# A change to a kernel

A Trainium2 kernel in raw Bass. Each change is traced through the code before it is run; then its result is given, and at the end why.

## The inputs

From the reference program:

~~~python
D_MODEL = 1024
BATCH = 1
SEQ = 512
DEPTH = 2
N_MIXERS = 2
N_REC_LAYERS = (DEPTH + 1) // 2
N_ATT_LAYERS = DEPTH // 2
EPS = 1e-6
D_RNN = D_MODEL
RG_BLOCKS = 4
RG_BW = D_RNN // RG_BLOCKS
CONV_W = 4
RG_C = 8.0
H_ATT = 16
D_QK = 64
D_V = 64
D_LAT = 128
H_IDX = 8
D_IDX = 64
TOPK_MAX = 256
Q_BLOCK = 128
ATT_SCALE = D_QK ** -0.5
IDX_W_SCALE = (H_IDX ** -0.5) * (D_IDX ** -0.5)
ATT_IN_SPLITS = [H_ATT * D_QK,
                 H_ATT * D_QK + D_LAT,
                 H_ATT * D_QK + D_LAT + H_IDX * D_IDX,
                 H_ATT * D_QK + D_LAT + H_IDX * D_IDX + D_IDX]
ATT_IN_DIM = ATT_IN_SPLITS[-1] + H_IDX
NUM_BUCKETS = 32
MAX_DISTANCE = 128
MAX_EXACT = NUM_BUCKETS // 2
D_FF = 4 * D_MODEL
DEPTH_2 = 1
GLA_HEADS = 4
GLA_KEY_DIM = D_MODEL // 2
GLA_VALUE_DIM = D_MODEL
GLA_HEAD_K = GLA_KEY_DIM // GLA_HEADS
GLA_HEAD_V = GLA_VALUE_DIM // GLA_HEADS
GATE_RANK = 16
GATE_NORMALIZER = 16.0
CHUNK = 64
POOL_GROUPS = 4
POOL_WIDTH = D_MODEL // 2
def setup_inputs(seed=0):
    out = dict(first_inputs(seed))
    for name, value in second_inputs(seed + 1).items():
        if name != "x":
            out[name + "_2"] = value
    return out
def setup_inputs(seed=0):
    import zlib
    import numpy as np
    out = dict(_drawn_inputs(seed))
    spreads = {}
    factors = {'rec_b_a': 8.0,
     'rec_b_x': 8.0,
     'att_kv_norm_g': 8.0,
     'rel_bias': 2.812,
     'b_decay_fwd_2': 4.916,
     'b_decay_bwd_2': 4.915,
     'gla_norm_2': 3.555,
     'pool_scale_2': 2.723,
     'norm_ffn_2': 2.672}
    for name, (base, spread) in spreads.items():
        noise = np.random.default_rng([zlib.crc32(name.encode()), seed]).standard_normal(out[name].shape)
        drawn = base * np.exp(spread * noise) if base else spread * noise
        out[name] = __import__('jax').numpy.asarray(drawn.astype(out[name].dtype))
    for name, factor in factors.items():
        out[name] = (out[name] * factor).astype(out[name].dtype)
    return out
~~~

## The kernel

This version passes the check below. Parts that the changes do not touch are left out, as marked.

~~~python
import concourse.bass as bass
from concourse import mybir
from contextlib import ExitStack
import numpy as np
F = mybir.dt.float32
R = mybir.dt.float32r
BF = mybir.dt.bfloat16
U32 = mybir.dt.uint32
ALU = mybir.AluOpType
ACT = mybir.ActivationFunctionType
KB = 1024
S = 512
FG = [(0, 8), (8, 8), (16, 6)]
class Ring:
    def __init__(self, banks, filled, emptied):
        self.banks, self.filled, self.emptied, self.slot = banks, filled, emptied, {}
    def add(self, *labels):
        for label in labels:
            assert label not in self.slot, label
            self.slot[label] = len(self.slot)
# ... lines 21 to 23 left out
    def bank(self, label):
        return self.banks[self.place(label)[0]]
# ... lines 26 to 28 left out
    def full(self, label):
        b, k = self.place(label)
        return self.filled[b], k + 1
    def free(self, label):
        b, k = self.place(label)
        return self.emptied[b], k + 1
    def put(self, label):
        return self.filled[self.place(label)[0]], 1
    def take(self, label):
        return self.emptied[self.place(label)[0]], 1
class Steps:
    def __init__(self, sem):
        self.sem, self.n = sem, 0
    def inc(self):
        self.n += 1
        return self.sem, 1
# ... lines 45 to 57 left out
def program(nc, I, out, scratch):
    ctx = ExitStack()
    def sem(name):
        return ctx.enter_context(nc.semaphore(name))
# ... lines 62 to 73 left out
    X = at("X", o_x, [128, 8, S])
    Ahi = at("Ahi", o_ahi, [128, 8, S], R)
    Alo = at("Alo", o_alo, [128, 8, S], R)
    stage = [at("stage", o_stage + i * 8 * KB, [128, 8, 256]) for i in range(2)]
    whi = [at("whi", o_whi + i * 8 * KB, [128, 8, 256], R) for i in range(2)]
    wlo = [at("wlo", o_wlo + i * 8 * KB, [128, 8, 256], R) for i in range(2)]
# ... lines 80 to 92 left out
    def f32(ap):
        return ap.bitcast(F)
    ident = const("ident", [128, 128])
    identb = const("identb", [128, 128], BF)
    ones = const("ones", [128, 128])
    onesc = const("onesc", [128, 1])
    epsc = const("epsc", [128, 1])
    cols0 = const("cols0", [128, 16])
    cols1 = const("cols1", [128, 128])
    cols2 = const("cols2", [128, 64])
    maskf = const("maskf", [128, 128])
    maskb = const("maskb", [128, 128])
    half = const("half", [128, 16])
    spl = const("spl", [128, 24])
    gnh = const("gnh", [128, 8])
    rtok = const("rtok", [128, 4])
    negb = const("negb", [128, 8])
    gfm = const("gfm", [128, 8])
    oss = const("oss", [128, 8])
    dec = at("dec", o_const + 4 * KB + 512, [128, 2, 8])
    banks = [ctx.enter_context(nc.psum_tensor(f"bank{i}", [128, 512], F)) for i in range(8)]
    ring = Ring(banks[:6], [sem(f"s_full{i}") for i in range(6)], [sem(f"s_free{i}") for i in range(6)])
# ... lines 115 to 128 left out
    r1, r2, nr1, nr2 = {}, {}, 0, 0
# ... lines 130 to 136 left out
    def c0(l, c):
        return cols0[:, 8 * l + c:8 * l + c + 1]
    def c1(name, i=0, n=1):
        return cols1[:, r1[name] + i:r1[name] + i + n]
    def c2(name, i=0, n=1):
        return cols2[:, r2[name] + i:r2[name] + i + n]
    units, u_of, u_end, on_pool = [], {}, {}, set()
    def wpiece(ap, k0, nk, n0, n, dst=0):
        return (slice(0, nk), slice(dst, dst + n), ap[k0 * 128:(k0 + nk) * 128, n0:n0 + n].rearrange("(k p) n -> p k n", p=128))
    def unit(label, *pieces):
        u_of[label] = len(units)
# ... lines 148 to 182 left out
    for label, n0 in ((("Q", 0), Q0), (("K", 0), K0), (("V", 0), V0), (("V", 1), V0 + 256), (("Q", 1), Q0 + 256), (("R", 0), R0),
                      (("K", 1), K0 + 256), (("R", 1), R0 + 256), (("GA", 0), GA0), (("V", 2), V0 + 512), (("R", 2), R0 + 512),
                      (("GA", 1), GA0 + 256), (("V", 3), V0 + 768), (("R", 3), R0 + 768), (("GA", 2), GA0 + 512), (("GA", 3), GA0 + 768)):
# ... lines 186 to 188 left out
    panels(("ya",), I["w_branch_gla_2"][0, :, :], 0, 1024)
    panels(("wo2",), I["w_out_2"][0, :, :], 0, 1024)
    plan_ffn(0)
    for g in range(3):
        if g < 2:
            plan_ffn(g + 1)
# ... lines 195 to 200 stand in the diff
        loaded[u % 2] += 16 * len(pieces)
        t_load.append(loaded[u % 2])
    def blocks(name, n, hook=()):
        for m in range(n):
            ring.add((*name, m))
            if m % 2 == 1 or m == n - 1:
                u_end[(*name, m // 2)] = (*name, m)
            if m == 1:
                ring.add(*hook)
    def pair(unit_label, *labels):
        ring.add(*labels)
        u_end[unit_label] = labels[-1]
    dot_groups = [[("dot", j, h) for h in range(i, i + 4)] for j in (1, 2, 3, 0) for i in (0, 4)]
    def ring_mlp(l):
        blocks(("up", l, 0), 8, [("root", l)])
        for g in range(4):
# ... lines 217 to 224 stand in the diff
    blocks(("gate",), 8)
    blocks(("ro",), 8)
    ring_mlp(0)
    pair("ckw", "c", "kw")
    ring.add("root_a")
    ring.add(("qi", 0), ("qi", 1), "wit", "cn", *dot_groups[0])
    u_end["qi", 0] = ("qi", 1)
    pair(("qi", 1), ("qi", 2), ("qi", 3))
    ring.add(*dot_groups[1], ("gv", 0), ("gv", 1))
    for m in range(8):
# ... lines 235 to 237 left out
        u_end["q", m // 2] = ("q", m)
# ... lines 239 to 257 left out
    for h in range(4):
# ... lines 259 to 268 left out
        u_end[between] = ("r", 1) if h == 0 else ("gz", 2 * (h - 1) + 1)
# ... lines 270 to 273 left out
        elif h < 3:
# ... lines 275 to 277 left out
    blocks(("gb",), 8)
    blocks(("u",), 4)
    for m in range(4):
        ring.add(("ya", m))
        u_end["ya", m // 2] = ("ya", m)
    ring.add(*[("pb", c) for c in range(8)])
    for m in range(4, 8):
        ring.add(("ya", m))
        u_end["ya", m // 2] = ("ya", m)
    blocks(("wo2",), 8)
    def ring_ffn(g):
        for j in range(0, FG[g][1], 2):
            pair(("fg", g, j), ("fg", g, j), ("fg", g, j + 1))
            if g == 0 and j == 0:
                ring.add("root_f")
            pair(("fu", g, j), ("fu", g, j), ("fu", g, j + 1))
    ring_ffn(0)
# ... lines 295 to 302 stand in the diff
    CONST = {name: i + 1 for i, name in enumerate(["ident0", "identb0", "ones", "onesc", "eps", "ident", "identb",
                                                   "maskf0", "maskb0", "maskf1", "masks", "maskb1", "maskb2"])}
    s_ahi, s_alo = sem("s_ahi"), sem("s_alo")
    FILL = {"rec": 0, "mlp0": 8, "att": 16, "mlp1": 24, "gla": 32, "ffn": 40}
    s_sq = sem("s_sq")
    SQ = {"mlp0": 0, "att": 8, "mlp1": 16, "ffn": 24, "out": 32}
    s_rstd = sem("s_rstd")
    RSTD = {"mlp0": 1, "att": 2, "mlp1": 3, "gla": 4, "ffn": 5}
    s_dve, s_act = sem("s_dve_steps"), sem("s_act_steps")
    s_ssq, s_diag, s_vec = sem("s_ssq"), sem("s_diag"), sem("s_vec")
    s_xc, s_xch, s_xcl, s_spl, s_spl2 = sem("s_xc"), sem("s_xch"), sem("s_xcl"), sem("s_spl"), sem("s_spl2")
    s_v, s_dec, s_a2, s_w1, s_r, s_ux, s_scan = (sem(n) for n in ("s_v", "s_dec", "s_a2", "s_w1", "s_r", "s_ux", "s_scan"))
    s_gelu, s_tap = sem("s_gelu"), sem("s_tap")
    s_mix, s_yh, s_yl = sem("s_mix"), sem("s_yh"), sem("s_yl")
    s_q, s_hhi, s_hlo = sem("s_q"), sem("s_hhi"), sem("s_hlo")
    s_uk, s_uv, s_sc, s_oh, s_kk = (sem(n) for n in ("s_uk", "s_uv", "s_sc", "s_oh", "s_kk"))
    s_g = [sem(f"s_g{i}") for i in range(2)]
    s_kkd, s_csq, s_c = (sem(n) for n in ("s_kkd", "s_csq", "s_c"))
    s_pen, s_found = [sem(f"s_pen{j}") for j in range(4)], sem("s_found")
    s_sco = [sem(f"s_sco{j}") for j in range(4)]
    s_rel, s_relp, s_relw = sem("s_rel"), sem("s_relp"), sem("s_relw")
    s_exp, s_rec, s_p, s_pv = (sem(n) for n in ("s_exp", "s_rec", "s_p", "s_pv"))
    s_osh, s_osl = sem("s_osh"), sem("s_osl")
    s_tsa, s_tsp = sem("s_tsa"), sem("s_tsp")
    s_wd, s_wp, s_ic, s_cm = sem("s_wd"), sem("s_wp"), sem("s_ic"), sem("s_cm")
    s_std, s_var, s_x2, s_sz = sem("s_std"), sem("s_var"), sem("s_x2"), sem("s_sz")
    s_abs, s_ln, s_cum, s_ex, s_ke, s_qe, s_xl, s_exl, s_kd = (sem(n) for n in (
        "s_abs", "s_ln", "s_cum", "s_ex", "s_ke", "s_qe", "s_xl", "s_exl", "s_kd"))
    s_st, s_o, s_osq, s_gno, s_gns, s_on, s_o2h, s_o2l = (sem(n) for n in ("s_st", "s_o", "s_osq", "s_gno", "s_gns", "s_on", "s_o2h", "s_o2l"))
# ... lines 332 to 338 stand in the diff
    diag = pool("diag", 20, [128, 4, 128])
    ssq = pool("ssq", 22, [128, 8])
    NT = 94
    sqt, sqa, std, rstd = (pool(n, NT + 2 * i, [128, S]) for i, n in enumerate(("sqt", "sqa", "std", "rstd")))
    gt = [pool("gt", 102 + 2 * i, [128, S]) for i in range(2)]
# ... lines 344 to 351 left out
    Hhi = [pool("Hhi", 32 * i, [128, 8, S], R) for i in range(2)]
    Hlo = [pool("Hlo", 16 + 32 * i, [128, 8, S], R) for i in range(2)]
# ... lines 354 to 380 left out
    sqb, sqt2 = gt
# ... lines 382 to 406 left out
    Y = at("Y", o_ahi, [128, 8, S])
    YT = pool("YT", 64, [128, 4, 1024])
# ... lines 409 to 437 left out
    def sync_program(e):
        def load(u):
            s = u % 2
            if u >= 2:
                e.wait_ge(s_lo[s], u // 2)
            if u == u_of["wo", 2]:
# ... lines 444 to 459 stand in the diff
            e.wait_ge(s_out[j], 16)
        e.wait_ge(s_sc, 16)
    def gpsimd_program(e):
        def lo(u):
            s = u % 2
            nk, n = whole(u)
            e.wait_ge(s_hi, u + 1)
            e.tensor_tensor(lo_of(u)[:, 0:nk, 0:n], stage[s][:, 0:nk, 0:n], f32(hi_of(u)[:, 0:nk, 0:n]), ALU.subtract).then_inc(s_lo[s], 1)
        def square(fill, m, ready):
            n = SQ[fill] + m
            e.wait_ge(*ready)
            if m == 0:
                e.tensor_tensor(sqa[:, :], X[:, m, :], X[:, m, :], ALU.mult).then_inc(s_sq, 1)
            else:
                e.wait_ge(s_sq, n)
                e.tensor_tensor(sqt[:, :], X[:, m, :], X[:, m, :], ALU.mult).then_inc(s_pstep, 1)
                pstep[0] += 1
                e.wait_ge(s_pstep, pstep[0])
                e.tensor_tensor(sqa[:, :], sqa[:, :], sqt[:, :], ALU.add).then_inc(s_sq, 1)
        pstep = [0]
        e.memset(ident[:, :], 0.0).then_inc(s_const, 1)
        e.memset(identb[:, :], 0.0).then_inc(s_const, 1)
        e.memset(ones[:, :], 1.0).then_inc(s_const, 1)
        e.memset(onesc[:, :], 1.0).then_inc(s_const, 1)
        e.memset(epsc[:, :], 1e-6).then_inc(s_const, 1)
# ... lines 485 to 490 left out
        e.dma_start(rows0[:, :], I["norm_mix_g"].rearrange("l (c p) -> (l c) p", p=128)).then_inc(s_v0, 16)
# ... lines 492 to 509 left out
        def relu_squared(l):
            for n in range(32):
                e.wait_ge(*ring.free(("up", l, n // 8, n % 8)))
                if n > 3 or l:
                    e.wait_ge(s_hlo, 32 * l + n - 3)
# ... lines 515 to 520 left out
        e.dma_start(w_uk[:, :, :], I["att_w_uk"][0, :, :, :].rearrange("(c a) d l -> (a d) c l", a=2)).then_inc(s_uk, 16)
        e.dma_start(rb[:, :], I["rel_bias"]).then_inc(s_oh, 16)
        e.dma_start(oh[:, :], I["onehot"]).then_inc(s_oh, 16)
# ... lines 524 to 529 left out
        e.dma_start(w_uv[:, :, :], I["att_w_uv"][0, :, :, :].rearrange("h c v -> c h v")).then_inc(s_uv, 16)
# ... lines 531 to 534 left out
        def add_score(j, h):
            nk = (j + 1) * 128
# ... lines 537 to 540 left out
            e.tensor_tensor(wsl, wsl, rel[h % 4][:, 0:nk], ALU.add).then_inc(s_relp, 1)
# ... lines 542 to 598 left out
        e.dma_start(wdec[0:16, :], I["w_decay_up_fwd_2"][0, :, :]).then_inc(s_wd, 16)
        e.dma_start(wdec[80:96, :], I["w_decay_up_bwd_2"][0, :, :]).then_inc(s_wd, 16)
# ... lines 601 to 616 left out
        e.dma_start(w_pool[:, :, :], I["w_pool_group_2"][0, :, :, :].rearrange("g p n -> p g n")).then_inc(s_wp, 16)
        for m in range(4):
            if m:
                e.wait_ge(s_po, m)
            e.dma_start(invc[:, :], I["invcount"][m:m + 1, :].broadcast_to([128, S])).then_inc(s_ic, 16)
# ... lines 622 to 628 left out
            square("ffn", m, ring.free(("wo2", m)))
        for g in range(3):
            for j in range(FG[g][1]):
                n = fcount[g, j]
                e.wait_ge(*ring.free(("fu", g, j)))
# ... lines 634 to 640 stand in the diff
            sem_, n = ring.before(label)
            if n:
                e.wait_ge(sem_, n)
            return ring.bank(label)
        def take_unit(label):
            u = u_of[label]
            e.wait_ge(s_lo[u % 2], u // 2 + 1)
            return u
        def three(ps, hi, lo, rh, rl, first, last):
            e.matmul(ps, hi, rh, start=first, stop=False)
            e.matmul(ps, hi, rl, start=False, stop=False)
            return e.matmul(ps, lo, rh, start=False, stop=last)
        def product(label, s, c0_, hi, lo, nk=8, k0=0, ka=0, width=128, ready=None, n0=0):
            ps = begin(label)
            for k in range(nk):
                if ready is not None:
                    e.wait_ge(ready, n0 + ka + k + 1)
                i = three(ps[0:width, :], hi_of(s)[:, k0 + k, c0_:c0_ + width], lo_of(s)[:, k0 + k, c0_:c0_ + width],
                          hi[:, ka + k, :], lo[:, ka + k, :], k == 0, k == nk - 1)
# ... lines 660 to 669 stand in the diff
                    hook()
        def transposes(label, parts, ident_=ident):
            ps = begin(label)
            for i, part in enumerate(parts):
                t = e.transpose(ps[:, i * 128:(i + 1) * 128], part, ident_[:, :])
            t.then_inc(*ring.put(label))
        def root(label, fill):
            ps = begin(label)
# ... lines 678 to 690 stand in the diff
            for j in range(4):
                t = e.matmul(ps[:, j * 128:(j + 1) * 128], ones[:, :], diag[:, j, :], start=True, stop=True)
            t.then_inc(*ring.put("root_x"))
            ps = begin("v1")
            e.wait_ge(s_v1, 16 * len(small1))
            e.transpose(ps[:, 0:nr1], rows1[0:nr1, :], ident[0:nr1, 0:nr1]).then_inc(*ring.put("v1"))
# ... lines 697 to 703 stand in the diff
            for g in range(2):
                for j in range(2):
                    product(("ga", n, g, j), s, j * 128, XCh, XCl, nk=2, k0=(n % 2) * 4 + g * 2, ka=2 * n, ready=s_xcl if g == 0 and j == 0 else None)
        gemm(("gate",), 8, Ahi, Alo, None, 0)
        for half in range(2):
            for m in range(4):
                if half == 0 and m % 2 == 0:
                    s = take_unit(("ro", m // 2))
                s = u_of["ro", m // 2]
                ps = ring.bank(("ro", m)) if half else begin(("ro", m))
                for k in range(4 * half, 4 * half + 4):
                    if m == 0:
                        e.wait_ge(s_yl, k + 1)
                    i = three(ps[:, :], hi_of(s)[:, k, m % 2 * 128:m % 2 * 128 + 128], lo_of(s)[:, k, m % 2 * 128:m % 2 * 128 + 128],
                              YSh[:, k, :], YSl[:, k, :], k == 0, k == 7)
                if half:
                    i.then_inc(*ring.put(("ro", m)))
        gemm(("ro",), 4, YSh, YSl, None, 0, first=4)
        def mlp(l):
            gemm(("up", l, 0), 8, Ahi, Alo, s_alo, FILL[f"mlp{l}"], hook=lambda: root(("root", l), f"mlp{l}"))
            for g in range(4):
                if g < 3:
                    gemm(("up", l, g + 1), 8, Ahi, Alo, None, 0)
                gemm(("dn", l, g), 8, Hhi[g % 2], Hlo[g % 2], s_hlo, 32 * l + 8 * g)
# ... lines 728 to 735 left out
        ps = begin("wit")
# ... lines 737 to 739 left out
        t.then_inc(*ring.put("wit"))
        ps = begin("cn")
        e.wait_ge(s_csq, 1)
        e.matmul(ps[:, :], ones[:, :], cvar[:, :], start=True, stop=True).then_inc(*ring.put("cn"))
        def dots_of(group):
            for label in group:
                _, j, h = label
                nk, p0 = (j + 1) * 128, (h % 2) * 64
                ps = begin(label)
                e.wait_ge(*ring.free(("qi", h // 2)))
                e.matmul(ps[:, 0:nk], qi[p0:p0 + 64, h // 2, j * 128:(j + 1) * 128], kk[p0:p0 + 64, 0:nk],
                         start=True, stop=True).then_inc(*ring.put(label))
# ... lines 752 to 758 left out
        for i in range(2):
            ps = begin(("gv", i))
            e.matmul(ps[0:16, 0:320], rb[:, :], oh[:, i * 320:(i + 1) * 320], start=True, stop=True).then_inc(*ring.put(("gv", i)))
# ... lines 762 to 774 left out
        for c in range(8):
            ps = begin(("K", c))
            e.matmul(ps[:, :], ukT[:, c, :], cT[:, :], start=True, stop=True).then_inc(*ring.put(("K", c)))
        def values_of(j, i):
# ... lines 779 to 781 left out
            e.matmul(ps[:, :], cT[:, j * 128:(j + 1) * 128], w_uv[:, 8 * i:8 * i + 8, :].rearrange("p h v -> p (h v)"),
                     start=True, stop=True).then_inc(*ring.put(("val", j, i)))
        def logits(t):
            j = tiles[2 * t][0]
            nk = (j + 1) * 128
# ... lines 787 to 796 left out
            for i in (2 * t, 2 * t + 1):
                e.matmul(ring.bank(("s", i))[:, 0:nk], identb[:, :], pen[:, wk_off[j]:wk_off[j] + nk], start=False, stop=True).then_inc(*ring.put(("s", i)))
# ... lines 799 to 851 left out
        ps = begin("ss")
        e.wait_ge(s_tsp, 14)
        e.matmul(ps[:, :], ones[:, :], sqa[:, :], start=True, stop=True).then_inc(*ring.put("ss"))
        ps = begin("ss2")
# ... lines 856 to 859 left out
        ps = begin("rt")
# ... lines 861 to 880 left out
        def scores(h):
            for d in range(2):
# ... lines 883 to 887 left out
                t.then_inc(*ring.put(("sc", h, d)))
# ... lines 889 to 891 left out
        def states(h, g):
            for d in range(2):
# ... lines 894 to 897 left out
                for par in range(2):
# ... lines 899 to 902 left out
                    t.then_inc(*ring.put(("kv", h, g, d, par)))
# ... lines 904 to 952 left out
        s = take_unit(("GA", 3))
        product(("gz", 6), s, 0, Ahi, Alo)
        product(("gz", 7), s, 128, Ahi, Alo)
        turn_outputs(3)
        gemm(("gb",), 8, Ahi, Alo, None, 0)
        gemm(("u",), 4, Ahi, Alo, None, 0)
        gemm(("ya",), 4, O2h, O2l, s_o2l, 0)
        e.wait_ge(s_wp, 16)
        for c in range(8):
            ps = begin(("pb", c))
            e.wait_ge(s_po, c // 2 + 1)
            e.matmul(ps[:, :], w_pool[:, c // 2, (c % 2) * 128:(c % 2 + 1) * 128], pooled[:, c // 2, :], start=True, stop=True).then_inc(*ring.put(("pb", c)))
        gemm(("ya",), 4, O2h, O2l, None, 0, first=4)
        gemm(("wo2",), 8, MGh, MGl, s_mgl, 0)
        def ffn_up(g):
            for j in range(0, FG[g][1], 2):
                s = take_unit(("fg", g, j))
                product(("fg", g, j), s, 0, Ahi, Alo, ready=s_alo if g == 0 and j == 0 else None, n0=FILL["ffn"])
                product(("fg", g, j + 1), s, 128, Ahi, Alo)
                if g == 0 and j == 0:
                    root("root_f", "ffn")
                s = take_unit(("fu", g, j))
# ... lines 975 to 999 stand in the diff
            s = u % 2
            nk, n = whole(u)
            e.wait_ge(s_w[s], t_load[u])
            if u >= 2:
                e.wait_ge(*ring.full(ends[u - 2]))
            e.activation(hi_of(u)[:, 0:nk, 0:n], stage[s][:, 0:nk, 0:n], ACT.Copy).then_inc(s_hi, 1)
        def scaled_hi(m, gc):
            e.activation(Ahi[:, m, :], X[:, m, :], ACT.Identity, scale=gc).then_inc(s_ahi, 1)
# ... lines 1008 to 1025 stand in the diff
        for j in range(4):
            if j:
                e.wait_ge(s_ssq, j)
            e.activation(xsq[:, :], xtok[:, j, :], ACT.Square, accum_out=ssq[:, j:j + 1]).then_inc(s_ssq, 1)
        e.wait_ge(s_ssq, 4)
        e.wait_ge(s_const, CONST["eps"])
        e.activation(ssq[:, 4:8], ssq[:, 0:4], ACT.Sqrt, bias=epsc[:, 0:1], scale=1.0 / 1024).then_inc(s_ssq, 1)
        hi(2)
        def first_tap(m):
            e.wait_ge(*ring.free(("xr", m)))
            e.activation(XC[:, m, :], pads[m % 3][:, 0:S], ACT.Identity, scale=c1("convw", m), bias=c1("convb", m)).then_inc(s_tap, 1)
        e.wait_ge(*ring.free("v1"))
        e.activation(spl[:, 16:24], c1("lam", 0, 8), ACT.Abs).then_inc(s_spl, 1)
        e.wait_ge(s_spl, 1)
        e.activation(spl[:, 16:24], spl[:, 16:24], ACT.Exp, scale=-1.0).then_inc(s_spl, 1)
# ... lines 1041 to 1043 left out
        for m in range(8):
# ... lines 1045 to 1049 left out
            e.activation(XCh[:, m, :], XC[:, m, :], ACT.Copy).then_inc(s_xch, 1)
        def gates(n):
            for g in range(2):
                for j in range(2):
                    c, label = 2 * n + j, ("ga", n, g, j)
                    e.wait_ge(*ring.full(label))
                    if g == 0:
                        e.activation(TR[:, c, :], ring.bank(label)[:, :], ACT.Tanh, bias=half[:, c:c + 1], scale=0.5).then_inc(*ring.take(label))
                    else:
                        if c > 1:
                            e.wait_ge(s_v, c - 1)
                        e.activation(tmp[c % 2][:, :], ring.bank(label)[:, :], ACT.Tanh, bias=half[:, 8 + c:9 + c], scale=0.5).then_inc(*ring.take(label))
        def decay(c):
# ... lines 1063 to 1065 left out
            e.activation(tmp[2 + c % 2][:, :], TR[:, c, :], ACT.Tanh, bias=spl[:, 8 + c:9 + c], scale=spl[:, 8 + c:9 + c]).then_inc(s_dec, 1)
            e.wait_ge(s_dec, 2 * c + 1)
            e.activation(TR[:, c, :], TR[:, c, :], ACT.Exp, bias=spl[:, c:c + 1], scale=spl[:, c:c + 1]).then_inc(s_dec, 1)
# ... lines 1069 to 1071 left out
        def y_high(c):
            e.wait_ge(s_mix, c + 1)
            e.activation(YSh[:, c, :], XC[:, c, :], ACT.Copy).then_inc(s_yh, 1)
# ... lines 1075 to 1087 left out
        for c in range(8):
            e.wait_ge(s_w1, c + 1)
            e.activation(U[:, c, :], U[:, c, :], ACT.Sqrt, scale=0.25).then_inc(s_r, 1)
# ... lines 1091 to 1146 left out
        def weighted(group):
            for n, label in enumerate(group):
                _, j, h = label
                nk = (j + 1) * 128
# ... lines 1151 to 1302 left out
        def out_hi(h):
            for c in (2 * h, 2 * h + 1):
                e.wait_ge(*ring.free(("on", h, c - 2 * h)))
                e.activation(O2h[:, c, :], QK[:, c, :], ACT.Copy).then_inc(s_o2h, 1)
# ... lines 1307 to 1343 left out
        for what, m in product_order(8):
            if what == "w" and m:
                hi(u_of["gb", m] + 1)
            if what == "e":
                e.wait_ge(*ring.free(("gb", m)))
                e.activation(M[:, m, :], rr[m % 2][:, :], ACT.Tanh, scale=0.5).then_inc(s_m, 1)
# ... lines 1350 to 1353 left out
        for c in range(8):
            e.wait_ge(*ring.free(("pb", c)))
            e.activation(M[:, c, :], M[:, c, :], ACT.Identity, scale=c2("psc", c)).then_inc(s_m2, 1)
        def merged(m):
            e.wait_ge(s_mg, m + 1)
            e.activation(MGh[:, m, :], TA[:, m, :], ACT.Copy, scale=0.5).then_inc(s_mgh, 1)
# ... lines 1360 to 1372 left out
        def ffn_up(g):
            for j in range(0, FG[g][1], 2):
                hi(u_of["fg", g, j] + 1)
                if g == 0 and j == 0:
                    std_of("root_f", 1024)
                for i in range(2):
                    n = fcount[g, j + i]
                    e.wait_ge(*ring.free(("fg", g, j + i)))
                    e.activation(ft[n % 4][:, :], fg[n % 4][:, :], ACT.Tanh, scale=0.5).then_inc(s_ft, 1)
                hi(u_of["fu", g, j] + 1)
                for i in range(2):
                    n = fcount[g, j + i]
                    e.wait_ge(s_fu, n + 1)
                    if j + i == 0 and g:
                        e.wait_ge(*(ring.full(("wo2", 7)) if g < 2 else ring.full(("fd", 0, 7))))
                    e.activation(Hhi[g % 2][:, j + i, :], fu[n % 4][:, :], ACT.Copy).then_inc(s_hhi, 1)
        ffn_up(0)
        for g in range(3):
            if g < 2:
                ffn_up(g + 1)
            for what, m in product_order(8):
                if what == "w" and u_of["fd", g, m] + 1 < len(units):
                    hi(u_of["fd", g, m] + 1)
                if what == "e" and g == 2:
                    e.wait_ge(*ring.free(("fd", g, m)))
# ... lines 1398 to 1403 stand in the diff
        for j in range(4):
            label = ("y", 1, j)
            e.wait_ge(*ring.full(label))
            e.activation(YT[:, j, 512:1024], ring.bank(label)[:, :], ACT.Copy, scale=rtok[:, j:j + 1]).then_inc(*ring.take(label))
    def vector_program(e):
        st = Steps(s_dve)
        def lo(u):
# ... lines 1411 to 1413 left out
            nk, n = whole(u)
            e.wait_ge(s_hi, u + 1)
            e.tensor_tensor(lo_of(u)[:, 0:nk, 0:n], stage[s][:, 0:nk, 0:n], f32(hi_of(u)[:, 0:nk, 0:n]), ALU.subtract).then_inc(s_lo[s], 1)
        def scaled_lo(fill, m, gc):
            e.wait_ge(s_ahi, FILL[fill] + m + 1)
            e.scalar_tensor_tensor(Alo[:, m, :], X[:, m, :], gc, f32(Ahi[:, m, :]), ALU.mult, ALU.subtract).then_inc(s_alo, 1)
        def add_x(label, m):
            e.wait_ge(*ring.full(label))
            e.tensor_tensor(X[:, m, :], X[:, m, :], ring.bank(label)[:, :], ALU.add).then_inc(*ring.take(label))
        def scale_out(dst, label):
            e.wait_ge(*ring.full(label))
            e.tensor_tensor(dst, ring.bank(label)[0:dst.shape[0], :], rstd[0:dst.shape[0], :], ALU.mult).then_inc(*ring.take(label))
        def root(label, fill):
# ... lines 1427 to 1445 stand in the diff
        e.reciprocal(ssq[:, 0:4], ssq[:, 4:8]).then_inc(*st.inc())
        e.wait_ge(*st.now())
        e.wait_ge(s_const, CONST["ident"])
        for j in range(4):
            e.tensor_scalar(diag[:, j, :], ident[:, :], ssq[:, j:j + 1], None, ALU.mult).then_inc(s_diag, 1)
        e.wait_ge(*ring.full("root_x"))
        e.tensor_copy(rstd[:, :], ring.bank("root_x")[:, :]).then_inc(*ring.take("root_x"))
        e.wait_ge(*ring.full("v1"))
        e.tensor_copy(cols1[:, 0:nr1], ring.bank("v1")[:, 0:nr1]).then_inc(*ring.take("v1"))
        e.wait_ge(*ring.full("v2"))
        e.tensor_copy(cols2[:, 0:nr2], ring.bank("v2")[:, 0:nr2]).then_inc(*ring.take("v2"))
        e.wait_ge(*ring.free("v1"))
        e.tensor_scalar(half[:, 0:16], cols1[:, r1["b_a"]:r1["b_a"] + 16], 0.5, None, ALU.mult).then_inc(s_vec, 1)
        e.wait_ge(*ring.free("v2"))
        e.tensor_scalar(gnh[:, :], c2("gln", 0, 8), 0.5, None, ALU.mult).then_inc(s_vec, 1)
        e.tensor_copy(negb[:, :], c2("bdf", 0, 8)).then_inc(s_vec, 1)
        def xc_low(m):
            e.wait_ge(s_xch, m + 1)
            e.tensor_tensor(XCl[:, m, :], XC[:, m, :], f32(XCh[:, m, :]), ALU.subtract).then_inc(s_xcl, 1)
        e.wait_ge(*ring.full(("x", 3, 1)))
        e.wait_ge(*ring.free("root_x"))
        def shifted(m):
            if m > 2:
                e.wait_ge(s_xc, m - 2)
            scale_out(pads[m % 3][:, 3:3 + S], ("xr", m))
        lo(1)
        shifted(0)
        for m in range(8):
            p, x = pads[m % 3], XC[:, m, :]
            if m < 7:
                shifted(m + 1)
            if m:
                xc_low(m - 1)
            if m == 2:
                e.tensor_scalar(spl[:, 0:8], c1("lam", 0, 8), 0.0, None, ALU.min).then_inc(*st.inc())
                e.wait_ge(*st.now())
                e.wait_ge(s_spl, 3)
                e.tensor_tensor(spl[:, 16:24], spl[:, 16:24], spl[:, 0:8], ALU.subtract).then_inc(*st.inc())
                e.wait_ge(*st.now())
                e.tensor_scalar(spl[:, 8:16], spl[:, 16:24], 4.0, None, ALU.mult).then_inc(s_spl2, 1)
                e.tensor_scalar(spl[:, 0:8], spl[:, 16:24], -4.0, None, ALU.mult).then_inc(s_spl2, 1)
            e.wait_ge(*ring.free(("xr", m)))
            e.wait_ge(s_tap, m + 1)
            for k in range(1, 4):
                i = e.scalar_tensor_tensor(x, p[:, k:k + S], c1("convw", 8 * k + m), x, ALU.mult, ALU.add)
                i.then_inc(*(st.inc() if k < 3 else (s_xc, 1)))
                if k < 3:
                    e.wait_ge(*st.now())
# ... lines 1494 to 1520 left out
        def y_low(*blocks_):
            for c in blocks_:
                e.wait_ge(s_yh, c + 1)
                e.tensor_tensor(YSl[:, c, :], XC[:, c, :], f32(YSh[:, c, :]), ALU.subtract).then_inc(s_yl, 1)
# ... lines 1525 to 1622 left out
        def score(j, h):
            nk = (j + 1) * 128
# ... lines 1625 to 1638 left out
        def rounds():
            for j in (1, 2, 3):
                nk = (j + 1) * 128
# ... lines 1642 to 1658 left out
        def soften(i):
            j, h = tiles[i]
            nk = (j + 1) * 128
# ... lines 1662 to 1880 left out
        for what, m in product_order(4):
            if what == "w":
                lo(u_of["u", m] + 1)
            if what == "e":
# ... lines 1885 to 1888 left out
                while n < 2 << m:
                    dst = us[0] if src is not us[0] else us[1]
                    e.tensor_tensor(dst[:, 8:16 + S], src[:, 8:16 + S], src[:, 8 + n:16 + S + n], ALU.add).then_inc(*st.inc())
                    e.wait_ge(*st.now())
# ... lines 1893 to 1895 left out
                e.tensor_tensor(pooled[:, m, :], src[:, s0:s0 + S], invc[:, :], ALU.mult).then_inc(*st.inc())
                e.wait_ge(*st.now())
                e.tensor_tensor(pooled[:, m, :], pooled[:, m, :], up[:, W:W + S], ALU.subtract).then_inc(s_po, 1)
        def branch(m):
# ... lines 1900 to 1902 left out
            e.scalar_tensor_tensor(TA[:, m, :], TA[:, m, :], 1.0, ring.bank(label)[:, :], ALU.add, ALU.mult).then_inc(*ring.take(label))
        def merged_lo(m):
            e.wait_ge(s_mgh, m + 1)
            e.scalar_tensor_tensor(MGl[:, m, :], TA[:, m, :], 0.5, f32(MGh[:, m, :]), ALU.mult, ALU.subtract).then_inc(s_mgl, 1)
# ... lines 1907 to 1910 left out
        for c in range(8):
# ... lines 1912 to 1914 left out
            e.scalar_tensor_tensor(M[:, c, :], M[:, c, :], 1.0, ring.bank(label)[:, :], ALU.add, ALU.mult).then_inc(*ring.take(label))
# ... lines 1916 to 1930 left out
        def ffn_up(g):
            for j in range(0, FG[g][1], 2):
                lo(u_of["fg", g, j] + 1)
                if g == 0 and j == 0:
                    root("root_f", "ffn")
                    e.wait_ge(*ring.full(("wo2", 7)))
                for i in range(2):
                    n = fcount[g, j + i]
                    if n > 3:
                        e.wait_ge(s_hlo, 64 + n - 3)
                    scale_out(fg[n % 4][:, :], ("fg", g, j + i))
                    e.wait_ge(s_ft, n + 1)
                    e.scalar_tensor_tensor(fg[n % 4][:, :], ft[n % 4][:, :], 1.0, fg[n % 4][:, :], ALU.add, ALU.mult).then_inc(s_fgate, 1)
                lo(u_of["fu", g, j] + 1)
                for i in range(2):
                    n, label = fcount[g, j + i], ("fu", g, j + i)
                    e.wait_ge(*ring.full(label))
                    e.scalar_tensor_tensor(fu[n % 4][:, :], ring.bank(label)[:, :], 0.5, rstd[:, :], ALU.mult, ALU.mult).then_inc(*ring.take(label))
                    e.wait_ge(s_hhi, 64 + n + 1)
                    e.tensor_tensor(Hlo[g % 2][:, j + i, :], fu[n % 4][:, :], f32(Hhi[g % 2][:, j + i, :]), ALU.subtract).then_inc(s_hlo, 1)
        ffn_up(0)
        for g in range(3):
            if g < 2:
                ffn_up(g + 1)
            for what, m in product_order(8):
                if what == "w" and u_of["fd", g, m] + 1 < len(units):
# ... lines 1957 to 1969 stand in the diff
    tensor_program(nc.tensor)
    scalar_program(nc.scalar)
    vector_program(nc.vector)
    ctx.close()
# ... lines 1974 to 2006 left out
~~~

## The check

Each version is built for the chip and then run in the instruction-level simulator with its race detector on. The run must end, and the outputs must be finite and agree with the reference within bounds. A version can fail by a data race, a semaphore race, a deadlock, NaN or inf, wrong values, a read of memory that it has not written, or a refusal by the build. The simulator fills memory that was never written with NaN and refuses most reads of bytes that still belong to an earlier tile.

## Change 1, to the kernel above

~~~diff
--- before.py
+++ after.py
@@ -195,6 +195,7 @@
         panels(("fd", g), fout, 0, 1024, *FG[g])
     s_w = [sem("s_load0"), sem("s_load1")]
     s_load_a, s_hi_a, s_lo_a = sem("s_load_a"), sem("s_hi_a"), sem("s_lo_a")
+    s_ahi_a, s_alo_a = sem("s_ahi_a"), sem("s_alo_a")
     s_hi, s_lo = sem("s_hi"), [sem("s_lo0"), sem("s_lo1")]
     loaded, t_load = [0, 0], []
     for u, pieces in enumerate(units):
@@ -217,8 +218,10 @@
             if g < 3:
                 blocks(("up", l, g + 1), 8)
             blocks(("dn", l, g), 8)
-    ring.add(*[("x", j, g) for j in range(4) for g in range(2)], "v0")
-    blocks(("xr",), 8, ["root_x", "v1", "v2"])
+    ring.add(("x", 0, 0), ("x", 0, 1), "v0", ("x", 1, 0), ("x", 1, 1), ("x", 2, 0), ("x", 2, 1), ("xr", 0), ("x", 3, 0), ("x", 3, 1), ("xr", 1),
+             "root_x", "v1", "v2", *[("xr", m) for m in range(2, 8)])
+    for m in range(4):
+        u_end["xr", m] = ("xr", 2 * m + 1)
     for n in range(4):
         ring.add(*[("ga", n, g, j) for g in range(2) for j in range(2)])
         u_end["ga", n // 2 * 2] = ("ga", n, 1, 1)
@@ -295,8 +298,10 @@
     for g in range(3):
         if g < 2:
             ring_ffn(g + 1)
-        blocks(("fd", g), 8)
-    ring.add(*[("y", 0, j) for j in range(4)], "rt2", *[("y", 1, j) for j in range(4)])
+            blocks(("fd", g), 8)
+    blocks(("fd", 2), 7)
+    ring.add(*[("y", 0, j) for j in range(4)], ("fd", 2, 7), *[("y", 1, j) for j in range(4)], "rt2")
+    u_end["fd", 2, 3] = ("fd", 2, 7)
     ends = [u_end[label] for label, u in sorted(u_of.items(), key=lambda x: x[1])]
     s_v0, s_v1, s_v2, s_xin = sem("s_v0"), sem("s_v1"), sem("s_v2"), [sem(f"s_xin{b}") for b in range(4)]
     s_const = sem("s_const")
@@ -332,7 +337,7 @@
     s_rth, s_sr, s_ta, s_m, s_uz, s_po = (sem(n) for n in ("s_rth", "s_sr", "s_ta", "s_m", "s_uz", "s_po"))
     s_m2, s_mg, s_mgh, s_mgl = (sem(n) for n in ("s_m2", "s_mg", "s_mgh", "s_mgl"))
     s_ft, s_fgate, s_fu = sem("s_ft"), sem("s_fgate"), sem("s_fu")
-    s_y, s_rtok = sem("s_y"), sem("s_rtok")
+    s_y, s_rtok, s_sq7, s_yt = sem("s_y"), sem("s_rtok"), sem("s_sq7"), sem("s_yt")
     s_out = [sem(f"s_out{j}") for j in range(4)]
     xtok = pool("xtok", 0, [128, 4, 1024])
     xsq = pool("xsq", 16, [128, 1024])
@@ -444,16 +449,17 @@
                 e.wait_ge(*ring.full(("t", 63)))
             for k, n, src in units[u]:
                 e.dma_start(stage[s][:, k, n], src).then_inc(s_w[s], 16)
+        xin = I["x"].rearrange("o (b p) n -> p (o b) n", p=128)
+        e.dma_start(xtok[:, 0, :], xin[:, 0, :]).then_inc(s_xin[0], 16)
         e.dma_start(stage[0][:, :, 0:128], units[0][0][2][:, :, 0:128]).then_inc(s_load_a, 16)
-        xin = I["x"].rearrange("o (b p) n -> p (o b) n", p=128)
-        for b in range(4):
+        for b in range(1, 4):
             e.dma_start(xtok[:, b, :], xin[:, b, :]).then_inc(s_xin[b], 16)
         e.dma_start(stage[0][:, :, 128:256], units[0][0][2][:, :, 128:256]).then_inc(s_w[0], 16)
         for u in range(1, len(units)):
             load(u)
         oview = out.rearrange("o (b p) n -> p (o b) n", p=128)
         for j in range(4):
-            e.wait_ge(*ring.free(("y", 0, j)))
+            e.wait_ge(s_yt, j + 1)
             e.wait_ge(*ring.free(("y", 1, j)))
             e.dma_start(oview[:, j, :], YT[:, j, :]).then_inc(s_out[j], 16)
         for j in range(4):
@@ -634,7 +640,7 @@
                 e.wait_ge(s_fgate, n + 1)
                 e.tensor_tensor(fu[n % 4][:, :], fu[n % 4][:, :], fg[n % 4][:, :], ALU.mult).then_inc(s_fu, 1)
         e.wait_ge(*ring.free("root_f"))
-        for m in range(8):
+        for m in range(7):
             square("out", m, ring.free(("fd", 2, m)))
     def tensor_program(e):
         def begin(label):
@@ -660,10 +666,7 @@
             i.then_inc(*ring.put(label))
         def gemm(name, n, hi, lo, ready, n0, nk=8, hook=None, first=0):
             for m in range(first, first + n):
-                if name == ("xr",) and m == 0:
-                    s = 0
-                    e.wait_ge(s_lo_a, 1)
-                elif m % 2 == 0 or name == ("xr",) and m == 1:
+                if m % 2 == 0:
                     s = take_unit((*name, m // 2))
                 product((*name, m), s, m % 2 * 128, hi, lo, nk=nk, ready=ready if m == first else None, n0=n0)
                 if m == 1 and hook:
@@ -678,13 +681,16 @@
             e.wait_ge(s_sq, SQ[fill] + 8)
             e.matmul(ps[:, :], ones[:, :], sqa[:, :], start=True, stop=True).then_inc(*ring.put(label))
         e.wait_ge(s_const, CONST["ident"])
-        for j in range(4):
+        def turn_x(j):
             e.wait_ge(s_xin[j], 16)
             for g in range(2):
                 transposes(("x", j, g), [xtok[:, j, (4 * g + c) * 128:(4 * g + c + 1) * 128] for c in range(4)])
+        turn_x(0)
         e.wait_ge(s_v0, 16)
         ps = begin("v0")
         e.transpose(ps[:, 0:16], rows0[:, :], ident[0:16, 0:16]).then_inc(*ring.put("v0"))
+        turn_x(1)
+        turn_x(2)
         def first_root():
             ps = begin("root_x")
             e.wait_ge(s_diag, 4)
@@ -697,7 +703,25 @@
             ps = begin("v2")
             e.wait_ge(s_v2, 16 * len(small2))
             e.transpose(ps[:, 0:nr2], rows2[0:nr2, :], ident[0:nr2, 0:nr2]).then_inc(*ring.put("v2"))
-        gemm(("xr",), 8, Ahi, Alo, s_alo, FILL["rec"], hook=first_root)
+        def first_product(m, half):
+            cols = slice(256 * half, 256 * half + 256)
+            ps = ring.bank(("xr", m)) if half else begin(("xr", m))
+            for k in range(8):
+                if m == 0:
+                    e.wait_ge(s_alo if half else s_alo_a, k + 1)
+                i = three(ps[:, cols], whi[0][:, k, m * 128:(m + 1) * 128], wlo[0][:, k, m * 128:(m + 1) * 128], Ahi[:, k, cols], Alo[:, k, cols], k == 0, k == 7)
+                if m == 0 and half == 0 and k == 3:
+                    turn_x(3)
+            if half:
+                i.then_inc(*ring.put(("xr", m)))
+        e.wait_ge(s_lo_a, 1)
+        first_product(0, 0)
+        first_product(0, 1)
+        take_unit(("xr", 0))
+        first_product(1, 0)
+        first_product(1, 1)
+        first_root()
+        gemm(("xr",), 6, Ahi, Alo, None, 0, first=2)
         for n in range(4):
             if n % 2 == 0:
                 s = take_unit(("ga", n))
@@ -975,25 +999,32 @@
                 product(("fu", g, j), s, 0, Ahi, Alo)
                 product(("fu", g, j + 1), s, 128, Ahi, Alo)
         ffn_up(0)
-        for g in range(3):
-            if g < 2:
-                ffn_up(g + 1)
+        for g in range(2):
+            ffn_up(g + 1)
             gemm(("fd", g), 8, Hhi[g % 2], Hlo[g % 2], s_hlo, 64 + FG[g][0], nk=FG[g][1])
-        def turn_y(g, j):
-            ps = begin(("y", g, j))
+        gemm(("fd", 2), 7, Hhi[0], Hlo[0], s_hlo, 64 + FG[2][0], nk=FG[2][1])
+        for j in range(4):
+            ps = begin(("y", 0, j))
             for c in range(4):
-                e.wait_ge(s_y, 4 * g + c + 1)
-                t = e.transpose(ps[:, c * 128:(c + 1) * 128], Y[:, 4 * g + c, j * 128:(j + 1) * 128], ident[:, :])
-            t.then_inc(*ring.put(("y", g, j)))
+                e.wait_ge(s_y, c + 1)
+                t = e.transpose(ps[:, c * 128:(c + 1) * 128], Y[:, c, j * 128:(j + 1) * 128], ident[:, :])
+            t.then_inc(*ring.put(("y", 0, j)))
+        product(("fd", 2, 7), u_of["fd", 2, 3], 128, Hhi[0], Hlo[0], nk=FG[2][1])
+        for c in range(4, 7):
+            for j in range(4):
+                ps = begin(("y", 1, j)) if c == 4 else ring.bank(("y", 1, j))
+                e.wait_ge(s_y, c + 1)
+                e.transpose(ps[:, (c - 4) * 128:(c - 3) * 128], Y[:, c, j * 128:(j + 1) * 128], ident[:, :])
+        ps = begin("rt2")
+        e.wait_ge(s_sq, SQ["out"] + 7)
+        e.wait_ge(s_sq7, 1)
         for j in range(4):
-            turn_y(0, j)
-        ps = begin("rt2")
-        e.wait_ge(s_sq, SQ["out"] + 8)
+            e.matmul(ps[:, j:j + 1], sqa[:, j * 128:(j + 1) * 128], ones[:, 0:1], start=True, stop=False)
+            t = e.matmul(ps[:, j:j + 1], sqb[:, j * 128:(j + 1) * 128], ones[:, 0:1], start=False, stop=True)
+        t.then_inc(*ring.put("rt2"))
+        e.wait_ge(s_y, 8)
         for j in range(4):
-            t = e.matmul(ps[:, j:j + 1], sqa[:, j * 128:(j + 1) * 128], ones[:, 0:1], start=True, stop=True)
-        t.then_inc(*ring.put("rt2"))
-        for j in range(4):
-            turn_y(1, j)
+            e.transpose(ring.bank(("y", 1, j))[:, 384:512], Y[:, 7, j * 128:(j + 1) * 128], ident[:, :]).then_inc(*ring.put(("y", 1, j)))
     def scalar_program(e):
         st = Steps(s_act)
         def hi(u):
@@ -1008,18 +1039,26 @@
         def std_of(label, n):
             e.wait_ge(*ring.full(label))
             e.activation(std[:, :], ring.bank(label)[:, :], ACT.Sqrt, bias=epsc[:, 0:1], scale=1.0 / n).then_inc(*ring.take(label))
-        e.wait_ge(s_load_a, 16)
-        e.activation(whi[0][:, :, 0:128], stage[0][:, :, 0:128], ACT.Copy).then_inc(s_hi_a, 1)
-        for j in range(4):
+        def copy_x(j):
             label = ("x", j, 0)
             e.wait_ge(*ring.full(label))
             e.activation(X[:, 0:4, j * 128:(j + 1) * 128], ring.bank(label)[:, :].rearrange("p (c t) -> p c t", c=4), ACT.Copy).then_inc(*ring.take(label))
+        def first_hi(half):
+            cols = slice(256 * half, 256 * half + 256)
+            for g in range(2):
+                for j in (2 * half, 2 * half + 1):
+                    e.wait_ge(*ring.free(("x", j, g)))
+                for c in range(4 * g, 4 * g + 4):
+                    e.activation(Ahi[:, c, cols], X[:, c, cols], ACT.Identity, scale=c0(0, c)).then_inc(s_ahi if half else s_ahi_a, 1)
+        copy_x(0)
+        e.wait_ge(s_load_a, 16)
+        e.activation(whi[0][:, :, 0:128], stage[0][:, :, 0:128], ACT.Copy).then_inc(s_hi_a, 1)
+        copy_x(1)
         e.wait_ge(*ring.free("v0"))
-        for g in range(2):
-            for j in range(4):
-                e.wait_ge(*ring.free(("x", j, g)))
-            for c in range(4 * g, 4 * g + 4):
-                scaled_hi(c, c0(0, c))
+        first_hi(0)
+        copy_x(2)
+        copy_x(3)
+        first_hi(1)
         e.wait_ge(s_w[0], 16)
         e.activation(whi[0][:, :, 128:256], stage[0][:, :, 128:256], ACT.Copy).then_inc(s_hi, 1)
         hi(1)
@@ -1398,6 +1437,12 @@
                     if m == 0:
                         e.wait_ge(*ring.full(("fu", 2, 5)))
                     e.activation(Y[:, m, :], X[:, m, :], ACT.Identity, scale=c2("fin2", m)).then_inc(s_y, 1)
+                    if m == 6:
+                        for j in range(4):
+                            label = ("y", 0, j)
+                            e.wait_ge(*ring.full(label))
+                            e.activation(YT[:, j, 0:512], ring.bank(label)[:, :], ACT.Copy).then_inc(*ring.take(label))
+                        e.activation(oss[:, 7:8], epsc[:, 0:1], ACT.Sqrt).then_inc(*st.inc())
         e.wait_ge(*ring.full("rt2"))
         e.activation(rtok[:, :], ring.bank("rt2")[:, 0:4], ACT.Sqrt, bias=epsc[:, 0:1], scale=1.0 / 1024).then_inc(*ring.take("rt2"))
         e.wait_ge(s_rtok, 1)
@@ -1427,19 +1472,28 @@
             e.wait_ge(*ring.free(label))
             e.reciprocal(rstd[:, :], std[:, :]).then_inc(s_rstd, 1)
             e.wait_ge(s_rstd, RSTD[fill])
-        e.wait_ge(s_hi_a, 1)
-        e.tensor_tensor(wlo[0][:, :, 0:128], stage[0][:, :, 0:128], f32(whi[0][:, :, 0:128]), ALU.subtract).then_inc(s_lo_a, 1)
-        for j in range(4):
+        def copy_x(j):
             label = ("x", j, 1)
             e.wait_ge(*ring.full(label))
             e.tensor_copy(X[:, 4:8, j * 128:(j + 1) * 128], ring.bank(label)[:, :].rearrange("p (c t) -> p c t", c=4)).then_inc(*ring.take(label))
+        def first_lo(half):
+            cols = slice(256 * half, 256 * half + 256)
+            for c in range(8):
+                e.wait_ge(s_ahi if half else s_ahi_a, c + 1)
+                e.scalar_tensor_tensor(Alo[:, c, cols], X[:, c, cols], c0(0, c), f32(Ahi[:, c, cols]), ALU.mult, ALU.subtract).then_inc(s_alo if half else s_alo_a, 1)
+        copy_x(0)
         e.wait_ge(*ring.full("v0"))
         e.tensor_copy(cols0[:, :], ring.bank("v0")[:, 0:16]).then_inc(*ring.take("v0"))
+        e.wait_ge(s_hi_a, 1)
+        e.tensor_tensor(wlo[0][:, :, 0:128], stage[0][:, :, 0:128], f32(whi[0][:, :, 0:128]), ALU.subtract).then_inc(s_lo_a, 1)
+        copy_x(1)
+        e.wait_ge(*ring.free("v0"))
+        first_lo(0)
+        copy_x(2)
+        copy_x(3)
+        first_lo(1)
         for i in range(3):
             e.memset(pads[i][:, 0:3], 0.0).then_inc(*st.inc())
-        e.wait_ge(*ring.free("v0"))
-        for c in range(8):
-            scaled_lo("rec", c, c0(0, c))
         e.wait_ge(s_hi, 1)
         e.tensor_tensor(wlo[0][:, :, 128:256], stage[0][:, :, 128:256], f32(whi[0][:, :, 128:256]), ALU.subtract).then_inc(s_lo[0], 1)
         e.wait_ge(s_ssq, 5)
@@ -1957,13 +2011,14 @@
                     lo(u_of["fd", g, m] + 1)
                 if what == "e":
                     add_x(("fd", g, m), m)
+        e.wait_ge(*ring.free(("fd", 2, 7)))
+        e.tensor_tensor(sqb[:, :], X[:, 7, :], X[:, 7, :], ALU.mult).then_inc(s_sq7, 1)
         e.wait_ge(*ring.free("rt2"))
         e.reciprocal(rtok[:, :], rtok[:, :]).then_inc(s_rtok, 1)
         e.wait_ge(s_rtok, 1)
         for j in range(4):
-            label = ("y", 0, j)
-            e.wait_ge(*ring.full(label))
-            e.tensor_scalar(YT[:, j, 0:512], ring.bank(label)[:, :], rtok[:, j:j + 1], None, ALU.mult).then_inc(*ring.take(label))
+            e.wait_ge(*ring.free(("y", 0, j)))
+            e.tensor_scalar(YT[:, j, 0:512], YT[:, j, 0:512], rtok[:, j:j + 1], None, ALU.mult).then_inc(s_yt, 1)
     s_pstep, s_decf = sem("s_pstep"), sem("s_decf")
     sync_program(nc.sync)
     gpsimd_program(nc.gpsimd)
~~~

### Trace

1. Hunks in order.
 - Adds `s_ahi_a`, `s_alo_a`.
 - Ring order at the start: the `x`, `v0`, `xr`, `root_x`, `v1`, `v2` labels are re-sequenced, with `u_end["xr", m]` set by hand.
 - Ring order at the end: `fd 2` gets seven blocks, then `y 0`, `("fd", 2, 7)`, `y 1`, `rt2`; `u_end["fd", 2, 3]` is reset.
 - Adds `s_sq7`, `s_yt`.
 - Sync: `xtok` block 0 is loaded ahead of the first weight half; the output waits on `s_yt`.
 - GpSimd: seven `square("out")` calls instead of eight.
 - Tensor, `gemm`: the special case for `xr` is dropped.
 - Tensor, start: `turn_x`, `first_product` in column halves, `first_root` called directly, then `gemm(("xr",), 6, ..., first=2)`.
 - Tensor, end: `y 1` transposes are spread over `c`, and `rt2` sums `sqa` and `sqb`.
 - Scalar: `copy_x`, `first_hi` in halves; `YT` copies and a dummy Sqrt at `m == 6`.
 - Vector: `copy_x`, `first_lo` in halves; `sqb` square; in-place `YT` scaling.

2. Ring numbering at the start. `add` gives `self.slot[label] = len(self.slot)`. The new relative numbers are x00=0, x01=1, v0=2, x10=3, x11=4, x20=5, x21=6, xr0=7, x30=8, x31=9, xr1=10, root_x=11, v1=12, v2=13, xr2=14 to xr7=19. The total is 20; the old one was 8+1+8+3=20, so later labels keep their banks. The ring holds `banks[:6]`. The body of `place` is left out. It returns a bank and a use number `k`, with one semaphore pair per bank and `k + 1` as the target, so consecutive labels rotate over the six banks and the previous user of a bank is six numbers lower.

3. Does each `begin` on the tensor queue have a previous user that gets emptied? In order:
 - x21 (6) needs x00 (0): scalar `copy_x(0)`, which needs only `full`.
 - xr0 (7) needs x01 (1): vector `copy_x(0)`.
 - x30 (8) needs v0 (2): vector `tensor_copy(cols0...)`.
 - x31 (9) needs x10 (3): scalar `copy_x(1)`.
 - xr1 (10) needs x11 (4): vector `copy_x(1)`.
 - root_x (11) needs x20 (5): scalar `copy_x(2)`.
 - v1 (12) needs x21 (6): vector `copy_x(2)`.
 - v2 (13) needs xr0 (7).
 The first seven are followed next, and the last in step 5.

4. Can tensor reach `first_root`? `first_product(0, 0)` waits `s_alo_a` 1..8 and runs `turn_x(3)` after k=3. `first_lo(0)` on vector needs `s_ahi_a` from `first_hi(0)`, which needs x0 and x1 emptied and `v0` emptied; none of those needs xr0 or x3. Then `copy_x(3)` on both engines gets x30 and x31, and `first_hi(1)`/`first_lo(1)` raise `s_ahi` and `s_alo` to 8. That meets `first_product(0, 1)`, `FILL["mlp0"] = 8` stays true, and `take_unit(("xr", 0))` gets `s_lo[0]` = 1 from the vector subtract of columns 128:256. xr0 and xr1 both reach `put`. Closed: tensor arrives.

5. Who empties xr0, and when? Its only printed `take` is `scale_out(pads[m % 3][:, 3:3 + S], ("xr", m))` in `shifted(0)` on vector. Vector's order after the low halves is: `diag`; `e.wait_ge(*ring.full("root_x"))` and copy; `e.wait_ge(*ring.full("v1"))` and copy; `e.wait_ge(*ring.full("v2"))` and copy into `cols2`; `half`, `gnh`, `negb`; `lo(1)`; then `shifted(0)`. So xr0 is emptied only after v2 is full.
 Tensor's order in `first_root` is root_x, v1, then `ps = begin("v2")`, which waits for xr0's emptying on the same bank: `emptied` of relative bank 1 must count x01 and xr0, value 2. It stands at 1, from x01. The v2 transpose, which would give `put("v2")`, comes after that wait.
 Tensor waits for vector's `take` of xr0; vector waits for tensor's `put` of v2. Scalar cannot help: `first_tap(0)` itself waits `ring.free(("xr", 0))`.

6. Check against the old order, as the count must agree with a passing version. Old numbers: x 0..7, v0=8, xr0=9, xr1=10, root_x=11, v1=12, v2=13. v2's previous user was number 7, x31, emptied by vector's early copy; v1's was x30. xr0's bank was reused only by number 15, xr3, after v2. So the old order had no cycle, and moving xr0 ahead of x30 and x31 made the cycle. Any number of entries ahead of these labels shifts them all alike, so the difference of six holds regardless.

7. Other start places. The two column halves of xr0 share one bank, and the second `start=True` clears bits over the whole bank. The Trainium skill's PSUM page says only bits are cleared and data stays, and half 0 is already complete, so the values stand. `Ahi` and `Alo` halves are each waited for by their own semaphores. `pads` memsets move later but stay before `shifted(0)`. The second half of `stage[0]` is covered by `s_w[0]` before scalar reads it.

8. The tail, relative numbers: fd 2 0..6 = 0..6, y0j = 7..10, fd27 = 11, y1j = 12..15, rt2 = 16. The total stays 17. fd27 needs fd25 emptied; y10 needs fd26; y11..y13 and rt2 need y00..y03, which scalar empties at `m == 6` after `Y` 0..6. Scalar waits for y0j, whose transposes need only `s_y` 1..4. No cycle there. `sqa` has seven squares, matching `SQ["out"] + 7`, and `sqb` is covered by `s_sq7`. The layout that places `sqb` beside other late tiles is partly left out, but the run would not reach it.

9. Weighing. The cycle in step 5 needs no special timing: both engines walk fixed in-order streams and each blocks before the instruction the other needs. The only reliance on an unprinted line is that the ring rotates over its six banks, which its fields and targets imply. No earlier race or unwritten read showed up. The forecast is a stop near the start of the kernel, with tensor at `begin("v2")` and vector at `ring.full("v2")`.

Verdict before the run: it deadlocks (chance of passing: 4 in 100).

### Result

The version deadlocked.

~~~text
DeadlockException: Deadlock detected!
simulate(): machine quiescent with 16 timeline(s) still parked — deadlock:
  Core 0: DVE waits for PE, PE waits for ACT, ACT waits for DVE.
  Core 0: DVE is stuck at I-12979 (TensorCopy, k
~~~

## Trying a fix

Step 5 names this cycle. The parked DVE `TensorCopy` is likely the copy into `cols2`, held by `ring.full("v2")`; the message is cut after `k`. ACT waits for DVE at `first_tap(0)`. "PE waits for ACT" likely reflects a shared `emptied` semaphore. The repair must empty `("xr", 0)` before that copy.

~~~diff
--- before.py
+++ after.py
@@ -1507,11 +1507,6 @@
         e.wait_ge(*ring.full("v1"))
         e.tensor_copy(cols1[:, 0:nr1], ring.bank("v1")[:, 0:nr1]).then_inc(*ring.take("v1"))
-        e.wait_ge(*ring.full("v2"))
-        e.tensor_copy(cols2[:, 0:nr2], ring.bank("v2")[:, 0:nr2]).then_inc(*ring.take("v2"))
         e.wait_ge(*ring.free("v1"))
         e.tensor_scalar(half[:, 0:16], cols1[:, r1["b_a"]:r1["b_a"] + 16], 0.5, None, ALU.mult).then_inc(s_vec, 1)
-        e.wait_ge(*ring.free("v2"))
-        e.tensor_scalar(gnh[:, :], c2("gln", 0, 8), 0.5, None, ALU.mult).then_inc(s_vec, 1)
-        e.tensor_copy(negb[:, :], c2("bdf", 0, 8)).then_inc(s_vec, 1)
         def xc_low(m):
             e.wait_ge(s_xch, m + 1)
@@ -1525,4 +1520,9 @@
         lo(1)
         shifted(0)
+        e.wait_ge(*ring.full("v2"))
+        e.tensor_copy(cols2[:, 0:nr2], ring.bank("v2")[:, 0:nr2]).then_inc(*ring.take("v2"))
+        e.wait_ge(*ring.free("v2"))
+        e.tensor_scalar(gnh[:, :], c2("gln", 0, 8), 0.5, None, ALU.mult).then_inc(s_vec, 1)
+        e.tensor_copy(negb[:, :], c2("bdf", 0, 8)).then_inc(s_vec, 1)
         for m in range(8):
             p, x = pads[m % 3], XC[:, m, :]
~~~

`shifted(0)` needs `rstd`, `pads` and a full `("xr", 0)`, none of which needs v2. Its take frees the bank, tensor fills v2, and vector goes on. Labels and counts stay as they were; `half` still raises `s_vec` first. The later `cols2` write is a risk if a left-out reader leans on `shifted(0)` alone. The reordered tail, which the deadlock hid, now runs for the first time; its order was recounted and closes. Chance of passing: 83 in 100.

The patched version passed the check.

The pass confirms that freeing `("xr", 0)` ahead of the v2 wait ends the deadlock; the patched version was not run on a chip. It cures the fault and keeps the change's label order. Tensor still waits at `begin("v2")`, ahead of xr2, until vector has done `lo(1)` and `shifted(0)`. Lifting `shifted` and its call above the old v2 wait would need a wait such as `e.wait_ge(*ring.free("root_x"))`, or an explicit drain, ahead of them, since `scale_out` reads the `rstd` that vector itself has just written; that form was not run. The forecast's "closes" rests on the left-out `place`. That ACT stands at `first_tap(0)` is inferred, since the lines that call it are left out.

## Why change 1 failed

The deciding rule comes from the code: on in-order queues, the take that frees a bank must not stand behind a wait for that bank's next user. Before the change v2 followed `("x", 3, 1)`, which vector emptied early. The Trainium skill's page on debugging hangs lists unsatisfiable semaphore waits as a cause, so a chip would hang as well (not run).

The trace in hindsight. The forecast before the run was right, and step 5 decided it. Recounted, 13 - 6 = 7 is xr0 in the new order and x31 in the old one, as step 6 says. The tail count of 17 in step 8 also holds. Its "need only `s_y` 1..4" leaves out that `begin(("y", 0, j))` also waits for `("fd", 2, 1)` to `("fd", 2, 4)` to be emptied; vector's `add_x` does that, so no cycle follows. Steps 2, 3, 5, 6, 8 and 9 rested on the left-out bodies of `place` and `before`, of which step 9 names only the rotation; the deadlock and its cure, with the numbering unchanged, fit rotation over six banks. Step 5 closed the cycle over tensor and vector and put scalar's wait beside it, while the message runs the ring through ACT. The doubts about the tail and the column halves were not settled by the deadlock; the patched version keeps both, and it passed.

To carry over. When labels in a bank ring are reordered, recompute for each moved label and its successors which label held the bank before it, here six places earlier, and check that its emptying instruction does not stand, in its own queue, behind a wait that needs the new user, directly or through another queue.
